# Rework of the end of the first expert pass: last block's sum split between ScalarE and TensorE, VectorE tail reordered, ScalarE and GpSimd branches restructured

A Trainium2 kernel in raw Bass, reviewed for correctness before it was run.

## The reference

~~~python
import jax, jax.numpy as jnp
from jax import lax
import numpy as np
D_MODEL = 1024
BATCH = 1
SEQ = 512
DEPTH = 1
DEC_BATCH = 8
DEC_SEQ = 1
PAST_LEN = 4096
PAGE_SIZE = 128
D_A = D_MODEL
D_B = D_MODEL
D_C = D_MODEL
K_A = 3
K_B = 31
CHUNK = 128
C_GROUPS = 8
C_HEAD = D_C // C_GROUPS
N_BRANCH = 3
SPLIT_WIDTHS = (D_A, D_A, D_A, D_B, D_B, D_C, D_C, N_BRANCH * D_MODEL)
D_IN_TOTAL = 3 * D_A + 2 * D_B + 2 * D_C + N_BRANCH * D_MODEL
N_EXPERTS = 16
N_EXPERT_GROUPS = 4
EXPERTS_PER_GROUP = N_EXPERTS // N_EXPERT_GROUPS
TOP_K = 2
D_EXPERT = D_MODEL // 2
ALPHA = (2 * DEPTH) ** 0.25
BETA = (8 * DEPTH) ** -0.25
LN_EPS = 1e-5
kernel_name = 'parallel_conv_chunkmlp_moe_decode_step'
def layer_norm(x, g, b):
    xf = x.astype(jnp.float32)
    mu = jnp.mean(xf, axis=-1, keepdims=True)
    xc = xf - mu
    var = jnp.mean(xc * xc, axis=-1, keepdims=True)
    return (xc * lax.rsqrt(var + LN_EPS) * g.astype(jnp.float32) + b.astype(jnp.float32)).astype(x.dtype)
def causal_dwconv(x_full, w):
    c = x_full.shape[-1]
    return lax.conv_general_dilated(x_full, w[:, None, :].astype(x_full.dtype), window_strides=(1,), padding='VALID',
                                    dimension_numbers=('NWC', 'WIO', 'NWC'), feature_group_count=c)
def chunk_spatial_gate(v, w_s, b_s):
    n, L, _ = v.shape
    ch = min(L, CHUNK)
    nc = -(-L // ch)
    lp = nc * ch
    if lp != L:
        v = jnp.pad(v, ((0, 0), (0, lp - L), (0, 0)))
    causal = jnp.tril(jnp.ones((ch, ch), dtype=bool))
    w = jnp.where(causal[None], w_s[:, :ch, :ch], 0).astype(v.dtype)
    vc = v.reshape(n, nc, ch, C_GROUPS, C_HEAD)
    s = jnp.einsum('gts,bcsgd->bctgd', w, vc) + jnp.swapaxes(b_s[:, :ch], 0, 1)[None, None, :, :, None].astype(v.dtype)
    return s.reshape(n, lp, D_C)[:, :L]
def token_mixer(x, ctx_a, ctx_b, w_in, conv_a_w, w_a_out, conv_b_w, conv_b_bias, norm_b_g, norm_b_b, w_b_out,
                v_norm_g, v_norm_b, w_spatial, b_spatial, w_c_out, w_o):
    z = jnp.einsum('bld,de->ble', x, w_in)
    a_bg, a_cg, a_h, b_val, b_gate, c_u, c_v, gate_pre = jnp.split(z, list(np.cumsum(SPLIT_WIDTHS)[:-1]), axis=-1)
    a_full = jnp.concatenate([ctx_a, a_cg * a_h], axis=1)
    y_a = jnp.einsum('blc,cd->bld', a_bg * causal_dwconv(a_full, conv_a_w), w_a_out)
    b_full = jnp.concatenate([ctx_b, b_val * jax.nn.sigmoid(b_gate)], axis=1)
    b_conv = causal_dwconv(b_full, conv_b_w) + conv_b_bias
    y_b = jnp.einsum('blc,cd->bld', jax.nn.silu(layer_norm(b_conv, norm_b_g, norm_b_b)), w_b_out)
    v = layer_norm(c_v, v_norm_g, v_norm_b)
    y_c = jnp.einsum('blc,cd->bld', c_u * chunk_spatial_gate(v, w_spatial, b_spatial), w_c_out)
    g_a, g_b, g_c = jnp.split(jax.nn.sigmoid(gate_pre), N_BRANCH, axis=-1)
    merged = g_a * y_a + g_b * y_b + g_c * y_c
    out = jnp.einsum('bld,de->ble', merged, w_o)
    return out, a_full[:, -(K_A - 1):], b_full[:, -(K_B - 1):], v
def moe_ffn(h, router_w, router_b, w_gate, w_up, w_down):
    n, L, d = h.shape
    t = h.reshape(n * L, d)
    logits = jnp.dot(t.astype(jnp.float32), router_w.astype(jnp.float32)) + router_b.astype(jnp.float32)
    probs = jax.nn.softmax(logits, axis=-1)
    grouped = probs.reshape(-1, N_EXPERT_GROUPS, EXPERTS_PER_GROUP)
    top_v, top_i = lax.top_k(grouped, TOP_K)
    best = jnp.argmax(jnp.sum(top_v, axis=-1), axis=-1)
    sel_v = jnp.take_along_axis(top_v, best[:, None, None], axis=1)[:, 0]
    sel_i = jnp.take_along_axis(top_i, best[:, None, None], axis=1)[:, 0] + best[:, None] * EXPERTS_PER_GROUP
    weights = sel_v / jnp.sum(sel_v, axis=-1, keepdims=True)
    gates = jnp.sum(jax.nn.one_hot(sel_i, N_EXPERTS, dtype=jnp.float32) * weights[..., None], axis=1).astype(h.dtype)
    out = jnp.zeros_like(t)
    for e in range(N_EXPERTS):
        u = jax.nn.silu(t @ w_gate[e]) * (t @ w_up[e])
        out = out + gates[:, e:e + 1] * (u @ w_down[e])
    return out.reshape(n, L, d)
def decoder_layer(x, ctx_a, ctx_b, w_in, conv_a_w, w_a_out, conv_b_w, conv_b_bias, norm_b_g, norm_b_b, w_b_out,
                  v_norm_g, v_norm_b, w_spatial, b_spatial, w_c_out, w_o, ln1_g, ln1_b, router_w, router_b,
                  expert_w_gate, expert_w_up, expert_w_down, ln2_g, ln2_b):
    m, new_a, new_b, v = token_mixer(x, ctx_a, ctx_b, w_in, conv_a_w, w_a_out, conv_b_w, conv_b_bias, norm_b_g,
                                     norm_b_b, w_b_out, v_norm_g, v_norm_b, w_spatial, b_spatial, w_c_out, w_o)
    h = layer_norm(ALPHA * x + m, ln1_g, ln1_b)
    f = moe_ffn(h, router_w, router_b, expert_w_gate, expert_w_up, expert_w_down)
    y = layer_norm(ALPHA * h + f, ln2_g, ln2_b)
    return y, new_a, new_b, v
def setup_inputs(seed: int = 0) -> dict:
    key = jax.random.key(seed)
    ks = iter(jax.random.split(key, 40))
    f32 = jnp.float32
    def nrm(shape, scale):
        return jax.random.normal(next(ks), shape, f32) * scale
    return {
        'x_prompt': nrm((BATCH, SEQ, D_MODEL), 1.0),
        'x_sample': nrm((DEC_BATCH, DEC_SEQ, D_MODEL), 1.0),
        'state_conv_a': nrm((DEPTH, DEC_BATCH, K_A - 1, D_A), 1.0),
        'state_conv_b': nrm((DEPTH, DEC_BATCH, K_B - 1, D_B), 1.0),
        'w_in': nrm((DEPTH, D_MODEL, D_IN_TOTAL), D_MODEL ** -0.5),
        'conv_a_w': nrm((DEPTH, K_A, D_A), K_A ** -0.5),
        'w_a_out': nrm((DEPTH, D_A, D_MODEL), BETA * D_A ** -0.5),
        'conv_b_w': nrm((DEPTH, K_B, D_B), K_B ** -0.5),
        'conv_b_bias': nrm((DEPTH, D_B), 0.02),
        'norm_b_g': 1.0 + nrm((DEPTH, D_B), 0.1),
        'norm_b_b': nrm((DEPTH, D_B), 0.02),
        'w_b_out': nrm((DEPTH, D_B, D_MODEL), BETA * D_B ** -0.5),
        'v_norm_g': 1.0 + nrm((DEPTH, D_C), 0.1),
        'v_norm_b': nrm((DEPTH, D_C), 0.02),
        'w_spatial': nrm((DEPTH, C_GROUPS, CHUNK, CHUNK), CHUNK ** -0.5),
        'b_spatial': 1.0 + nrm((DEPTH, C_GROUPS, CHUNK), 0.1),
        'w_c_out': nrm((DEPTH, D_C, D_MODEL), BETA * D_C ** -0.5),
        'w_o': nrm((DEPTH, D_MODEL, D_MODEL), BETA * D_MODEL ** -0.5),
        'ln1_g': 1.0 + nrm((DEPTH, D_MODEL), 0.1),
        'ln1_b': nrm((DEPTH, D_MODEL), 0.02),
        'router_w': nrm((D_MODEL, N_EXPERTS), D_MODEL ** -0.5),
        'router_b': nrm((N_EXPERTS,), 0.01),
        'expert_w_gate': nrm((DEPTH, N_EXPERTS, D_MODEL, D_EXPERT), D_MODEL ** -0.5),
        'expert_w_up': nrm((DEPTH, N_EXPERTS, D_MODEL, D_EXPERT), D_MODEL ** -0.5),
        'expert_w_down': nrm((DEPTH, N_EXPERTS, D_EXPERT, D_MODEL), BETA * D_EXPERT ** -0.5),
        'ln2_g': 1.0 + nrm((DEPTH, D_MODEL), 0.1),
        'ln2_b': nrm((DEPTH, D_MODEL), 0.02),
    }
def reference(x_prompt, x_sample, state_conv_a, state_conv_b, w_in, conv_a_w, w_a_out, conv_b_w, conv_b_bias,
              norm_b_g, norm_b_b, w_b_out, v_norm_g, v_norm_b, w_spatial, b_spatial, w_c_out, w_o, ln1_g, ln1_b,
              router_w, router_b, expert_w_gate, expert_w_up, expert_w_down, ln2_g, ln2_b):
    xp, xs = x_prompt, x_sample
    pa, pb, sa, sb, sv = [], [], [], [], []
    zero_a = jnp.zeros((xp.shape[0], K_A - 1, D_A), xp.dtype)
    zero_b = jnp.zeros((xp.shape[0], K_B - 1, D_B), xp.dtype)
    for l in range(DEPTH):
        lp = dict(w_in=w_in[l], conv_a_w=conv_a_w[l], w_a_out=w_a_out[l], conv_b_w=conv_b_w[l],
                  conv_b_bias=conv_b_bias[l], norm_b_g=norm_b_g[l], norm_b_b=norm_b_b[l], w_b_out=w_b_out[l],
                  v_norm_g=v_norm_g[l], v_norm_b=v_norm_b[l], w_spatial=w_spatial[l], b_spatial=b_spatial[l],
                  w_c_out=w_c_out[l], w_o=w_o[l], ln1_g=ln1_g[l], ln1_b=ln1_b[l], router_w=router_w,
                  router_b=router_b, expert_w_gate=expert_w_gate[l], expert_w_up=expert_w_up[l],
                  expert_w_down=expert_w_down[l], ln2_g=ln2_g[l], ln2_b=ln2_b[l])
        xp, na, nb, _ = decoder_layer(xp, zero_a, zero_b, **lp)
        pa.append(na)
        pb.append(nb)
        xs, na, nb, v = decoder_layer(xs, state_conv_a[l], state_conv_b[l], **lp)
        sa.append(na)
        sb.append(nb)
        sv.append(v)
    return (xp, xs, jnp.stack(pa), jnp.stack(pb), jnp.stack(sa), jnp.stack(sb), jnp.stack(sv))
_drawn_inputs = setup_inputs
def setup_inputs(seed=0):
    import zlib
    import numpy as np
    out = dict(_drawn_inputs(seed))
    spreads = {}
    factors = {'norm_b_b': 8.0, 'v_norm_b': 2.778, 'ln2_b': 2.816, 'conv_b_bias': 3.829}
    for name, (base, spread) in spreads.items():
        noise = np.random.default_rng([zlib.crc32(name.encode()), seed]).standard_normal(out[name].shape)
        drawn = base * np.exp(spread * noise) if base else spread * noise
        out[name] = __import__('jax').numpy.asarray(drawn.astype(out[name].dtype))
    for name, factor in factors.items():
        out[name] = (out[name] * factor).astype(out[name].dtype)
    return out
~~~

## The kernel before

This version passed the check below.

Parts that the change does not touch are left out, as marked.

~~~python
from contextlib import ExitStack, nullcontext
import concourse.bass as bass
from concourse import mybir
F32 = mybir.dt.float32
F32R = mybir.dt.float32r
BF16 = mybir.dt.bfloat16
I32 = mybir.dt.int32
ALU = mybir.AluOpType
ACT = mybir.ActivationFunctionType
AX = mybir.AxisListType
P = 128
D = 1024
KB = D // P
TP, TS = 512, 8
T = TP + TS
HALF = T // 2
NTB = 5
KA, KC = 3, 31
E, EF = 16, 512
FB = EF // P
GROUPS, PER_GROUP = 4, 4
CH = 4
CW = D * FB // CH
N_RING = 6
RING_AT = {"gate": (0, 1, 2, 3), "up": (4, 5, 0, 1), "down": (2, 3, 4, 5), "last": (0, 1, 2, 3), "gate0": (2, 3, 4, 5), "up0": (0, 1, 2, 3)}
C = 96
PASSES = -(-T // C)
TURN = [PER_GROUP * (t % GROUPS) + t // GROUPS for t in range(E)]
EARLY = E - GROUPS
ALPHA = 2.0 ** 0.25
EPS = 1e-5
A_BG, A_CG, A_H, B_VAL, B_GATE, C_U, C_V, G_A, G_B, G_C = (D * i for i in range(10))
R_CONVB, R_CONVA, R_BIAS, R_NBG, R_NBB, R_VG, R_VB, R_L1G, R_L1B, R_STA = 0, 31, 34, 35, 36, 37, 38, 39, 40, 41
NROWS = R_STA + 2 * TS
N_TAIL = 38 + 10 + TS
N_S1 = 0
N_GA = N_S1 + 6 * KB
N_U = N_GA + 2 * KB
N_GC = N_U + KB
N_GB = N_GC + 2 * KB
N_WO = N_GB + 2 * KB
N_END = N_WO + KB
ROUNDS = [("rows", 1), ("sb0", 0), ("sb1", 1), ("meanV", 0),
# ... lines 44 to 48 left out
DONE = {name: i + 1 for i, (name, _) in enumerate(ROUNDS)}
TILE = dict(ROUNDS)
BEFORE = {name: next((n for n, t in reversed(ROUNDS[:i]) if t == tile), None) for i, (name, tile) in enumerate(ROUNDS)}
# ... lines 52 to 72 left out
def build(nc, x_prompt, x_sample, state_conv_a, state_conv_b, w_in, conv_a_w, w_a_out, conv_b_w, conv_b_bias,
# ... lines 74 to 76 left out
    h_rows = nc.dram_tensor("h_rows", (T, D), F32, kind="Internal").ap()
    y_rows = nc.dram_tensor("y_rows", (PASSES * E * C, D), F32, kind="Internal").ap()
# ... lines 79 to 86 left out
    with ExitStack() as ctx:
        U = KB * T * 4
# ... lines 89 to 105 left out
        def sem(name):
            return ctx.enter_context(nc.semaphore(name))
# ... lines 108 to 128 left out
        WB = KB * EF * 4
# ... lines 130 to 140 left out
        CS = D // (P // TS)
# ... lines 142 to 217 left out
        pr = [ctx.enter_context(nc.psum_tensor(f"pr{i}", [P, 2, 512], F32)) for i in range(2)]
        work = [ctx.enter_context(nc.psum_tensor(f"work{i}", [P, 2, 512], F32)) for i in range(2)]
# ... lines 220 to 268 left out
        MATRICES = ("gate", "up", "down")
# ... lines 270 to 283 left out
        READ = {"rows": (setup_done, 1), "sb0": (setup_done, 2), "sb1": (setup_done, 3),
# ... lines 285 to 328 left out
        def _(sp):
# ... lines 330 to 376 left out
            def expert_load(ps, s, x, kind):
                view, k = views[kind]
                sp.dma_start(w_e[kind][s][:].rearrange("p (k n) -> p k n", k=k), view[:, bass.ds(x * k, k), :]).then_inc(ps.landed[kind][s], 16)
            def reload(ps, s, x, kind, t):
                sp.wait_ge(ps.done[kind], t * CH + (2 * CH if kind == "down" else CH))
                expert_load(ps, s, x, kind)
            def store(ps, e, t, row0):
                sp.wait_ge(ps.y_ready, t + 2)
                sp.dma_start(y_rows[bass.ds(e * C + row0, C), :], y_out[:]).then_inc(ps.stored, 16)
            def load_back():
                sp.dma_start(h_back[:, 0:4, :], h_rows[0:TP, :].rearrange("(b p) n -> p b n", p=P)).then_inc(back_in, 16)
                for i in range(2):
                    sp.dma_start(sh_back[:, i * (CS // 2):(i + 1) * (CS // 2)],
                                 h_rows[TP:T, :].rearrange("s (i c x) -> i s c x", i=2, x=CS // 2)[i]).then_inc(back_in, 16)
                for i, row in enumerate((ln2_g, ln2_b)):
                    sp.dma_start(ln2_rows[:, i, :], row[0].partition_broadcast(P)).then_inc(ln_in, 16)
                    for s in range(TS):
                        k = P // TS
                        sp.dma_start(sln2[s * k:(s + 1) * k, i, :], row[0].rearrange("(c f) -> c f", f=CS)).then_inc(ln_in, 16)
            def expert_pass(ps, row0, n0):
                def step(e, m, i2, expert):
                    if m <= 12:
                        reload(ps, m % 3, expert(3), "gate", e + n0)
                        reload(ps, m % 3, expert(3), "up", e + n0)
                    if m == E - 1 and ps is first:
                        sp.wait_ge(ps.done["down"], (E - 1) * CH)
                        load_back()
                    if m:
# ... lines 405 to 433 left out
            def results_out():
                for b in range(2):
                    sp.wait_ge(added, b + 1)
                    sp.dma_start(y_prompt[0, b * P:(b + 1) * P, :], y_b[:, b, :]).then_inc(fin_out[0], 16)
                sp.wait_ge(fin_ready, 1)
                sp.dma_start(y_sample[:, 0, :].rearrange("s (c f) -> (s c) f", f=CS), sy_a).then_inc(fin_out[0], 16)
                sp.wait_ge(added, 3)
                sp.dma_start(y_prompt[0, 2 * P:3 * P, :], y_b[:, 2, :]).then_inc(fin_out[0], 16)
            n_max = further_passes(sp)
            with sp.If(n_max > C):
                sp.wait_ge(first.stored, 16 * E)
                sp.wait_ge(first.half_stored, 32)
                sp.wait_ge(partial_ready, NTB)
                for b in range(4):
                    sp.wait_ge(y_b_in[b], 16)
                sp.wait_ge(end_mm, 6)
                sp.wait_ge(ln_in, 16 * 2 * (TS + 1))
                sp.sem_inc(further.stored, 16)
                with sp.Fori(0, PASSES - 1) as q:
                    for s in range(3):
                        for which in MATRICES:
                            expert_load(further, s, TURN[s], which)
# ... lines 456 to 458 left out
                sp.wait_ge(further.stored, 16 * (E * (PASSES - 1) + 1))
                sp.wait_ge(further.half_stored, 32 * (PASSES - 1))
                load_back()
                sp.sem_inc(y_read, 1)
# ... lines 463 to 470 left out
        def _(pool):
# ... lines 472 to 478 left out
            pool.memset(eps_t[:, 1:2], EPS / ALPHA ** 2)
            pool.memset(eps_t[:, 0:1], EPS).then_inc(const_ready, 1)
            def lower(slot, n):
                for h in range(2):
# ... lines 483 to 513 left out
            def gather(ps, m, t):
# ... lines 515 to 517 left out
                pool.indirect_dma_start(out=hs[:], out_offset=None, in_=h_rows,
                                        in_offset=bass.IndirectOffsetOnAxis(ap=ids[:, m % 2:m % 2 + 1], axis=0)).then_inc(ps.gathered, 16)
            def gather_second():
                pool.wait_ge(first.ids_ready, 3)
                pool.indirect_dma_start(out=hs_second[:], out_offset=None, in_=h_rows,
                                        in_offset=bass.IndirectOffsetOnAxis(ap=ids[:, 1:2], axis=0)).then_inc(second_in, 16)
            def expert_pass(ps, n0):
                gather(ps, 0, n0)
# ... lines 526 to 552 left out
            def fetch(dst, slot, landed, table, blocks=range(4)):
                for b in blocks:
                    pool.indirect_dma_start(out=dst[:, b, :], out_offset=None, in_=table,
                                            in_offset=bass.IndirectOffsetOnAxis(ap=slot[:, b:b + 1], axis=0)).then_inc(landed[b], 16)
            def fetch_samples(dst, which, landed, table):
                pool.indirect_dma_start(out=dst, out_offset=None, in_=table.rearrange("r (c f) -> (r c) f", f=CS),
                                        in_offset=bass.IndirectOffsetOnAxis(ap=s_idx[:, which:which + 1], axis=0)).then_inc(landed[4], 16)
            pool.wait_ge(slots_ready, 3)
            pool.wait_ge(first.stored, 16 * (EARLY + 1))
            pool.wait_ge(first.done["down"], (E - 1) * CH)
            fetch(y_a, slot_early, y_a_in, y_rows[0:EARLY * C, :])
            pool.wait_ge(slots_ready, 4)
            pool.wait_ge(first.stored, 16 * E)
            fetch(y_b, slot_ready, y_b_in, y_rows[0:(E - 1) * C, :], (0, 1))
            pool.wait_ge(end_dve, 3)
            fetch_samples(sy_a, 0, y_a_in, y_rows[0:EARLY * C, :])
            fetch(y_b, slot_ready, y_b_in, y_rows[0:(E - 1) * C, :], (2, 3))
            n_max = further_passes(pool)
            with pool.If(n_max > C):
                pool.wait_ge(first.stored, 16 * E)
                pool.wait_ge(first.half_stored, 32)
                with pool.Fori(0, PASSES - 1) as q:
                    expert_pass(further, q * E)
                    pool.wait_ge(further.stored, q * (16 * E) + 16 * (E + 1))
                    pool.wait_ge(further.half_stored, q * 32 + 32)
                pool.wait_ge(y_read, 1)
                fetch(y_a, slot_a, y_a_in, y_rows)
                fetch_samples(sy_a, 1, y_a_in, y_rows)
                fetch(y_b, slot_b, y_b_in, y_rows)
                fetch_samples(sy_b, 2, y_b_in, y_rows)
            with pool.Else():
                pool.wait_ge(first.half_stored, 32)
                fetch_samples(sy_b, 2, y_b_in, y_rows[0:E * C, :])
            for b in range(3):
                pool.wait_ge(std2_ready, (5, 8, 9)[b])
                pool.tensor_tensor(y_b[:, b, :], y_a[:, b, :], ln2_rows[:, 1, :], ALU.add).then_inc(added, 1)
        @block.scalar
        def _(act):
            act.sem_inc(evacuated, 2)
            def round_w(slot, use, n):
                act.wait_ge(raw_in[slot], use * 16 + 16)
                act.wait_ge(proj_done, n + 1)
                for h in range(2):
                    k = slice(h * KB // 2, (h + 1) * KB // 2)
                    act.activation(w_hi[:, slot, k], raw[:, slot, k], ACT.Copy).then_inc(w_rounded, 1)
            def evacuate(n, src, out, func=ACT.Copy):
                act.wait_ge(proj_done, n + 3)
                act.activation(out, src[:, :, 0:HALF], func).then_inc(evacuated, 1)
            def halves(ap):
                return ap.rearrange("p (h t) -> p h t", h=2)
            act.wait_ge(x_turned, 1)
            act.activation(x_hi[:, :, TP:T], pr[1][:, 0, 0:KB * TS].rearrange("p (k s) -> p k s", s=TS), ACT.Copy).then_inc(x_rounded, 1)
            for b in range(4):
                if b == 3:
                    round_w(0, 0, 0)
                act.wait_ge(x_turned, b + 2)
                act.activation(x_hi[:, :, b * P:(b + 1) * P], x_tile[b][:].rearrange("p h (k t) -> p (h k) t", t=P), ACT.Copy).then_inc(x_rounded, 1)
            def next_w(s, use, n):
                round_w(1 - s, use if s == 0 else use + 1, n + 1)
            def late_load(r):
# ... lines 613 to 621 left out
                if r == 5:
                    act.dma_start(rb[:], router_b.partition_broadcast(P)).then_inc(late_in, 16)
            def column_block(j, with_loads=False):
                for r, (out, func, g) in enumerate(((halves(ev[0][:]), ACT.Sigmoid, 1), (halves(ev[1][:]), ACT.Copy, 1),
                                                    (None, ACT.Copy, 0), (halves(ev[2][:]), ACT.Copy, 2),
# ... lines 627 to 641 left out
            def round_wo(i):
                act.wait_ge(proj_done, N_WO + i + 1)
                for h in range(2):
                    k = slice(h * KB // 2, (h + 1) * KB // 2)
                    act.wait_ge(wo_centred, KB // 2 * (h + 1))
                    act.activation(w_hi[:, i % 2, k], wo[h][:, :, i * P:(i + 1) * P], ACT.Copy).then_inc(w_rounded, 1)
            def gate_pairs(n0, m0, count, with_b=False, last=False, between=None):
                if last:
                    gate_pairs(n0, m0, count - 2)
# ... lines 651 to 680 left out
            def spread_mean():
                root("varV", 0)
                act.wait_ge(x_split, 7)
                act.wait_ge(conv_done, KB)
                act.activation(x_spread[:], rep(x_sum[:], 2, P), ACT.Copy, scale=ALPHA / D).then_inc(x_rounded, 1)
            gate_pairs(N_GA, 0, 4)
            gate_pairs(N_GA + 8, 4, 2, between=spread_mean)
            gate_pairs(N_GA + 12, 6, 2)
            act.wait_ge(round_done, DONE["meanX"])
            act.activation(x_mean[:, 0:TP], work[TILE["meanX"]][:, 0, :], ACT.Copy).then_inc(x_mean_ready, 1)
            act.activation(x_mean[:, TP:T], work[TILE["meanX"]][:, 1, 0:TS], ACT.Copy).then_inc(x_mean_ready, 1)
            for c in range(4):
                act.wait_ge(round_done, DONE[f"vt{c}"])
                act.activation(vt[:, c, :].rearrange("p (h t) -> p h t", h=2), work[TILE[f"vt{c}"]][:], ACT.Copy).then_inc(vt_ready, 1)
            act.wait_ge(round_done, DONE["tails"])
            act.activation(tails[:].rearrange("p (h t) -> p h t", h=2), work[TILE["tails"]][0:N_TAIL], ACT.Copy).then_inc(tails_ready, 1)
            root("varB", 1)
            act.wait_ge(tails_ready, 1)
# ... lines 699 to 707 left out
            for i in range(KB):
# ... lines 709 to 712 left out
                act.wait_ge(sq_ready, i + 1)
                act.activation(m[:, i, :], m[:, i, :], ACT.Copy, scale=par[:, i * NROWS + R_L1G:i * NROWS + R_L1G + 1]).then_inc(zg_ready, 1)
            def rounded_parts(ps, kind, s, use, t, free=(), last=False, chunks=range(CH), opening=False, second=False, slots=None):
                act.wait_ge(ps.landed[kind][s], use * 16 + 16)
                for i in chunks:
                    if i not in free:
                        act.wait_ge(*before_chunk(ps, "up" if slots == "up" else kind, i, t + (1 if slots == "up" else 0), last or slots == "down", second))
                    act.activation(rounded(kind, i, last, opening, slots), chunk(kind, s, i), ACT.Copy).then_inc(ps.hi[kind], 1)
            act.wait_ge(var_logits_mm, 1)
            tok_sq = pr[1][:, 0, 0:2 * NTB].rearrange("p (b c) -> p b c", c=2)
            act.activation(r_tok[:, 0:4].unsqueeze(2), tok_sq[:, 0:4, 0:1], ACT.Sqrt, bias=eps_t[:, 0:1]).then_inc(tok_std, 1)
            act.activation(r_tok[0:TS, 4:5].unsqueeze(2), tok_sq[0:TS, 4:5, 0:1], ACT.Sqrt, bias=eps_t[0:TS, 0:1]).then_inc(tok_std, 1)
            act.wait_ge(tok_std, 2)
            act.activation(agg[0:1, 0, 1:2], eps_t[0:1, 0:1], ACT.Exp)
            rounded_parts(first, "gate", 0, 0, 0, free=range(CH), chunks=(0, 1, 2), opening=True)
            rounded_parts(first, "up", 0, 0, 0, free=(0, 1), chunks=(0, 1), opening=True)
            act.wait_ge(var_logits_mm, 2)
            act.activation(lg[0:E, :].rearrange("p (h t) -> p h t", h=2), pr[0][0:E, :, 0:HALF], ACT.Copy).then_inc(lg_ready, 1)
            act.wait_ge(logits_ready, 1)
            act.activation(probs[:], probs[:], ACT.Exp).then_inc(exp_ready, 1)
            def u_in_last(ps, t, part):
                act.wait_ge(ps.u_turned, t * 2 + 1 + part)
                act.activation(u_hi_last[:, part * FB // 2:(part + 1) * FB // 2].rearrange("p f t -> p (f t)"),
                               pr[1][:, 0, part * FB // 2 * C:(part + 1) * FB // 2 * C], ACT.Copy).then_inc(ps.u_hi_ready, 1)
            def tokens_in(ps, m, t):
                act.wait_ge(ps.turned, t + 2)
                act.activation(hs_hi[:, m % 2].rearrange("p (h k) t -> p h (k t)", h=2), work[0][:, :, 0:KB // 2 * C], ACT.Copy).then_inc(ps.hs_hi_ready, 1)
            def u_in(ps, t):
                act.wait_ge(ps.u_turned, t * 2 + 2)
                act.activation(u_hi[:].rearrange("p f t -> p (f t)"), pr[1][:, 0, 0:FB * C], ACT.Copy).then_inc(ps.u_hi_ready, 2)
            def rows_out(ps, t):
                act.wait_ge(ps.done["down"], t * CH + 2 * CH)
                act.wait_ge(ps.stored, t * 16 + 16)
                act.activation(y_out[:].rearrange("p (h n) -> p h n", h=2), work[1][0:C], ACT.Copy).then_inc(ps.y_ready, 1)
            def last_gate_in(ps, t):
                act.wait_ge(ps.ids_ready, t + 2)
                act.activation(gate_parts[:], pr[1][0:C, 1, 2:5], ACT.Copy, accum_out=last_gate[:]).then_inc(ps.half_ready, 1)
            def last_rows_out(ps, t, q, row0):
                x = E - 1
                act.wait_ge(ps.half_ready, q * 3 + 1)
                for h in range(2):
                    cols = slice(h * D // 2, (h + 1) * D // 2)
                    act.wait_ge(ps.done["down"], t * CH + CH + 2 * (h + 1))
                    if ps is first:
                        act.activation(y_last_hi[:, cols], work[0][0:C, h, :], ACT.Copy, scale=last_gate[:]).then_inc(end_act, 1)
                        act.wait_ge(end_dve, 4 + h)
                    act.activation(y_last[:, cols], work[0][0:C, h, :], ACT.Copy, scale=last_gate[:]).then_inc(ps.half_ready, 1)
                    act.wait_ge(ps.half_ready, q * 3 + (h + 2))
                    act.dma_start(y_rows[bass.ds(x * C + row0, C), cols], y_last[:, cols]).then_inc(ps.half_stored, 16)
                if ps is further:
                    act.wait_ge(ps.stored, t * 16 + 16)
                    act.sem_inc(ps.y_ready, 1)
            def gate_silu(ps, t):
                act.wait_ge(ps.done["gate"], t * CH + CH)
                act.wait_ge(ps.u_ready, t * 2 + 2)
                act.activation(silu[:], pr[0][0:C, 0, :], ACT.Silu).then_inc(ps.silu_ready, 1)
            def expert_pass(ps, n0, uses, q, row0):
                if ps is further:
                    act.wait_ge(ps.done["down"], n0 * CH + CH)
                    rounded_parts(ps, "gate", 0, uses[0], n0, free=range(CH), opening=True)
                    rounded_parts(ps, "up", 0, uses[0], n0, free=(0, 1), chunks=(0, 1), opening=True)
# ... lines 774 to 809 left out
                act.wait_ge(ps.y_ready, t + 1)
                act.dma_start(y_rows[bass.ds((E - 2) * C + row0, C), :], y_out[:]).then_inc(ps.stored, 16)
                rounded_parts(ps, "down", 0, uses[0] + 5, t, last=True, chunks=(0, 1))
                if ps is first:
                    act.wait_ge(end_mm, 1)
                    act.activation(share[:], pr[1][0:C, 1, :], ACT.Copy).then_inc(end_act, 1)
                u_in_last(ps, t, 0)
                rounded_parts(ps, "down", 0, uses[0] + 5, t, last=True, chunks=(2, 3))
                u_in_last(ps, t, 1)
                last_rows_out(ps, t, q, row0)
            act.sem_inc(first.silu_ready, 1)
            act.sem_inc(first.y_ready, 1)
            act.wait_ge(h_stored, 16 * NTB)
            expert_pass(first, 0, (0, 0, 0), 0, 0)
            def deviation(b):
                s = b % 2
                act.wait_ge(var_ready, (1, 2, 4, 7)[b])
                act.activation(wide(y_b[:, b, :]), z_tile[b][:], ACT.Square, bias=agg[:, s, 1:2],
                               accum_out=agg[:, s, 2:3]).then_inc(std2_ready, 1)
                act.wait_ge(std2_ready, (1, 3, 6, 10)[b])
                act.activation(agg[:, s, 3:4], agg[:, s, 2:3], ACT.Sqrt, scale=1.0 / D, bias=eps_t[:, 1:2]).then_inc(std2_ready, 1)
            def scaled(b):
                act.wait_ge(var_ready, (3, 5, 6)[b])
                act.activation(y_a[:, b, :], y_a[:, b, :], ACT.Copy, scale=agg[:, b % 2, 3:4]).then_inc(std2_ready, 1)
            def normalised():
                deviation(0)
                deviation(1)
                act.wait_ge(var_ready, 3)
                act.activation(sz_in, sy_a, ACT.Copy).then_inc(end_act, 1)
                scaled(0)
                deviation(2)
                act.wait_ge(end_mm, 7)
                act.activation(s_agg[:, 1:2], pr[0][:, 0, 2 * CS:2 * CS + 1], ACT.Copy, scale=-1.0).then_inc(end_act, 1)
                act.wait_ge(end_act, 5)
                act.activation(sy_b, sz, ACT.Square, bias=s_agg[:, 1:2], accum_out=s_agg[:, 2:3]).then_inc(end_act, 1)
                scaled(1)
                act.wait_ge(end_mm, 8)
                act.activation(s_agg[:, 3:4], pr[0][:, 0, 2 * CS + 2:2 * CS + 3], ACT.Sqrt, bias=eps_t[:, 1:2]).then_inc(end_act, 1)
                scaled(2)
                deviation(3)
                for h in range(2):
                    act.wait_ge(fin_ready, 2 + h)
                    cols = slice(h * D // 2, (h + 1) * D // 2)
                    act.dma_start(y_prompt[0, 3 * P:4 * P, cols], y_a[:, 3, cols]).then_inc(fin_out[1], 16)
            n_max = further_passes(act)
            with act.If(n_max > C):
                act.sem_inc(further.silu_ready, 1)
                act.sem_inc(further.y_ready, 1)
                with act.Fori(0, PASSES - 1) as q:
                    expert_pass(further, q * E, (q * 6, q * 5, q * 5), q, q * (E * C) + E * C)
                act.nop()
            with act.Else():
                act.nop()
            act.activation(r_tok[0:1, 0:1], eps_t[0:1, 0:1], ACT.Sqrt)
            normalised()
        @block.tensor
        def _(pe):
            pe.sem_inc(proj_done, 2)
            pe.wait_ge(const_ready, 1)
            pe.wait_ge(xs_in, 16)
            for k in range(KB):
                mm = pe.transpose(pr[1][:, 0, k * TS:(k + 1) * TS], xs_tok[:, k * P:(k + 1) * P], ident[0:TS, 0:TS])
            mm.then_inc(x_turned, 1)
            for b in range(4):
# ... lines 874 to 1133 left out
            def expert_pass(ps, n0):
# ... lines 1135 to 1141 left out
                def step(e, m, i2, expert):
# ... lines 1143 to 1149 left out
                    if m == E - 1:
# ... lines 1151 to 1156 left out
                        if ps is first:
                            pe.wait_ge(end_dve, 1)
                            for b in range(4):
                                mm = pe.transpose(pr[1][0:C, 1, b * P:(b + 1) * P], share_tok[:, b, :], ident[:])
# ... lines 1161 to 1165 left out
                        return
                    product(ps, "gate", s, t, x_hi_t, x_lo_t, lambda h: pr[0][0:C, 0, :], 1, lo_waits=m == 0, opening=m == 0)
                    if m <= 13:
                        find_ids(ps, t + 2, m == 13)
# ... lines 1170 to 1178 left out
                if ps is first:
                    pe.wait_ge(const_ready, 6)
                    pe.wait_ge(end_dve, 2)
                    pe.wait_ge(end_act, 1)
                    pe.matmul(pr[1][:, 1, 8:13], spread[:], s_own[:], start=True, stop=True).then_inc(end_mm, 1)
                down_last(ps, t, 0, 0)
                turn_u_part(ps, t, 1)
                down_last(ps, t, 1, 0)
                down_last(ps, t, 0, 1)
                down_last(ps, t, 1, 1)
                if ps is first:
                    share_last()
            def share_last():
                def others(b):
                    for h in range(2):
                        pe.matmul(z_tile[b][:, h, :], ident[:], y_a[:, b, h * D // 2:(h + 1) * D // 2], start=True, stop=False)
                def own(b, h):
                    n = slice(b * P, (b + 1) * P)
                    cols = slice(h * D // 2, (h + 1) * D // 2)
                    for y in (y_last_hi, y_last_lo):
                        mm = pe.matmul(z_tile[b][:, h, :], share[:, n], y[:, cols], start=b == 0 and y is y_last_hi, stop=y is y_last_lo)
                    return mm
                pe.wait_ge(partial_ready, 2)
                others(1)
                for h in range(2):
                    pe.wait_ge(end_act, 2 + h)
                    pe.wait_ge(end_dve, 4 + h)
                    mm = own(0, h)
                mm.then_inc(end_mm, 1)
                own(1, 0)
                own(1, 1).then_inc(end_mm, 1)
                for b in (2, 3):
                    pe.wait_ge(partial_ready, b + 1)
                    if b == 3:
                        pe.wait_ge(first.half_ready, 3)
                    others(b)
                    own(b, 0)
                    own(b, 1).then_inc(end_mm, 1)
            pe.sem_inc(first.turned, 1)
            pe.sem_inc(first.done["down"], CH)
            pe.wait_ge(h_tok_ready, NTB)
            expert_pass(first, 0)
            def sample_means():
                pe.wait_ge(end_dve, 6)
                pe.matmul(pr[0][:, 0, 2 * CS:2 * CS + 1], block_mean[:], s_agg[:, 0:1], start=True, stop=True).then_inc(end_mm, 1)
                pe.wait_ge(end_act, 6)
                pe.matmul(pr[0][:, 0, 2 * CS + 2:2 * CS + 3], block_mean[:], s_agg[:, 2:3], start=True, stop=True).then_inc(end_mm, 1)
            n_max = further_passes(pe)
            with pe.If(n_max > C):
                pe.sem_inc(further.turned, 1)
                pe.sem_inc(further.done["down"], CH)
                pe.wait_ge(first.half_ready, 3)
                with pe.Fori(0, PASSES - 1) as q:
                    expert_pass(further, q * E)
                    pe.wait_ge(further.y_ready, q * E + (E + 1))
# ... lines 1234 to 1239 left out
        def _(dve):
# ... lines 1241 to 1473 left out
            EARLY_LOW = {1: (0,), 4: (1, 2)}
# ... lines 1475 to 1597 left out
            def expert_pass(ps, n0):
# ... lines 1599 to 1657 left out
                if ps is first:
                    dve.wait_ge(back_in, 48)
                    partial(0, 16)
                low_parts(ps, "down", 0, t, (2,), last=True)
                u_low_last(ps, t, 1)
                if ps is first:
                    spread_samples()
                low_parts(ps, "down", 0, t, (3,), last=True)
                if ps is first:
                    partial(1, 16)
                    share_low(0)
                    others_first()
                    share_low(1)
                    partial(2, 16)
                    partial(3, 16)
            s_wm = s_w2
            def find_slots():
                do(dve.tensor_tensor(t2[:], oh1[:], e_off[:], ALU.mult))
                step(dve.tensor_tensor(probs[:], oh1[:], pos[:], ALU.mult))
                step(dve.tensor_tensor(oh1[:], oh2[:], e_off[:], ALU.mult))
                step(dve.tensor_tensor(oh2[:], oh2[:], pos[:], ALU.mult))
                do(dve.tensor_reduce(s_pair[:, 0, :], t2[:], AX.X, ALU.add))
                do(dve.tensor_reduce(s_pos[:, 0, :], probs[:], AX.X, ALU.add))
                do(dve.tensor_reduce(s_pair[:, 1, :], oh1[:], AX.X, ALU.add))
# ... lines 1682 to 1721 left out
            def share_marks():
                dve.tensor_tensor(share_tok[:], rep(iota, 1, 4), posm[:, 0:4, TURN[E - 1]:TURN[E - 1] + 1].to_broadcast([P, 4, C]),
                                  ALU.is_equal).then_inc(end_dve, 1)
            def spread_samples():
                last[0] = chain
                dve.wait_ge(end_mm, 2)
                step(dve.tensor_copy(s_spread[:], pr[1][:, 1, 8:13]))
                dve.scalar_tensor_tensor(s_idx[:], s_spread[:, 0:3], float(P // TS), id_cols[:, 0, 1:2].to_broadcast([P, 3]), ALU.mult,
                                         ALU.add).then_inc(end_dve, 1)
            def others_first():
                dve.wait_ge(partial_ready, 1)
                dve.wait_ge(y_b_in[0], 16)
                do(dve.scalar_tensor_tensor(y_a[:, 0, :], y_b[:, 0, :], s_wm[:, 0:1], y_a[:, 0, :], ALU.mult, ALU.add))
            def partial(b, landed):
                dve.wait_ge(y_a_in[b], landed)
                to = y_a[:, b, :] if landed == 16 else z_tile[b][:].rearrange("p h t -> p (h t)")
                dve.scalar_tensor_tensor(plain(to), plain(y_a[:, b, :]), s_wa[:, b:b + 1], paired(h_back[:, b, :]), ALU.mult,
                                         ALU.add).then_inc(partial_ready, 1)
            def sample_partial(landed):
                dve.wait_ge(y_a_in[4], landed)
                dve.scalar_tensor_tensor(plain_s(sy_a), plain_s(sy_a), s_spread[:, 3:4], paired_s(sh_back), ALU.mult, ALU.add).then_inc(partial_ready, 1)
            def share_low(h):
                cols = slice(h * D // 2, (h + 1) * D // 2)
                dve.wait_ge(end_act, 2 + h)
                dve.scalar_tensor_tensor(y_last_lo[:, cols], work[0][0:C, h, :], last_gate[:], y_last_hi[:, cols].bitcast(F32), ALU.mult,
                                         ALU.subtract).then_inc(end_dve, 1)
            def partials_late():
                sample_partial(16)
            def partials_again():
                for b in range(4):
                    partial(b, 32)
                sample_partial(32)
                do(dve.tensor_copy(s_wm[:], s_w1[:]))
                settle()
            def results(late_partials=None):
                def summed_up(b):
                    s = b % 2
                    dve.wait_ge(y_b_in[b], 16 if late_partials else 32)
                    dve.wait_ge(end_mm, b + 3)
                    others, weight = (y_a[:, 0, :], 1.0) if late_partials and b == 0 else (y_b[:, b, :], s_wm[:, b:b + 1])
# ... lines 1762 to 1764 left out
                def normalise(b):
                    s = b % 2
                    to_var.wait(0 if b == 3 else 1)
                    out = z_tile[3][:] if b == 3 else wide(y_a[:, b, :])
                    dve.wait_ge(std2_ready, (1, 3, 6, 10)[b])
                    do(dve.scalar_tensor_tensor(out, z_tile[b][:], agg[:, s, 1:2], wide(ln2_rows[:, 0, :]), ALU.add, ALU.mult))
                    dve.wait_ge(std2_ready, (2, 4, 7, 11)[b])
                    chain.wait()
                    if b < 3:
                        do(dve.reciprocal(agg[:, s, 3:4], agg[:, s, 3:4]), to_var)
                        return
                    do(dve.reciprocal(agg[:, s, 3:4], agg[:, s, 3:4]))
                    settle()
                    for h in range(2):
                        cols = slice(h * D // 2, (h + 1) * D // 2)
                        do(dve.scalar_tensor_tensor(y_a[:, 3, cols], z_tile[3][:, h, :], agg[:, s, 3:4], ln2_rows[:, 1, cols], ALU.mult,
                                                    ALU.add), to_fin)
                last[0] = chain
                summed_up(0)
                if late_partials:
                    late_partials()
                summed_up(1)
                normalise(0)
                summed_up(2)
                dve.wait_ge(y_b_in[4], 16)
                dve.wait_ge(end_act, 4)
                dve.wait_ge(partial_ready, NTB)
                do(dve.scalar_tensor_tensor(sz, sy_b, s_spread[:, 4:5], sz_in, ALU.mult, ALU.add, accum_out=s_agg[:, 0:1]), Tally(dve, end_dve, 5))
                last[0] = chain
                normalise(1)
                normalise(2)
                summed_up(3)
                dve.wait_ge(end_act, 7)
                do(dve.scalar_tensor_tensor(sz, sz, s_agg[:, 1:2], sln2[:, 0, :], ALU.add, ALU.mult))
                do(dve.reciprocal(s_agg[:, 3:4], s_agg[:, 3:4]))
                settle()
                do(dve.scalar_tensor_tensor(sy_a, sz, s_agg[:, 3:4], sln2[:, 1, :], ALU.mult, ALU.add), to_fin)
                last[0] = chain
                normalise(3)
            dve.sem_inc(first.ids_ready, 1)
            dve.sem_inc(first.u_ready, 2)
            dve.wait_ge(const_ready, 5)
# ... lines 1807 to 1813 left out
            with dve.Else():
                dve.sem_inc(further.ids_ready, 1)
                dve.sem_inc(further.u_ready, 2)
                partials_late()
                dve.wait_ge(first.half_ready, 3)
                with dve.Fori(0, PASSES - 1) as q:
                    dve.tensor_scalar(posm[:], posm[:], -float(C), None, ALU.add).then_inc(more_posm, 1)
                    dve.wait_ge(more_posm, q + 1)
                    expert_pass(further, q * E)
                dve.wait_ge(back_in, 96)
                partials_again()
                dve.wait_ge(partial_ready, 2 * NTB)
                dve.wait_ge(ln_in, 2 * 16 * 2 * (TS + 1))
                results()
_INS = ['x_prompt', 'x_sample', 'state_conv_a', 'state_conv_b', 'w_in', 'conv_a_w', 'w_a_out', 'conv_b_w', 'conv_b_bias',
        'norm_b_g', 'norm_b_b', 'w_b_out', 'v_norm_g', 'v_norm_b', 'w_spatial', 'b_spatial', 'w_c_out', 'w_o', 'ln1_g', 'ln1_b',
        'router_w', 'router_b', 'expert_w_gate', 'expert_w_up', 'expert_w_down', 'ln2_g', 'ln2_b']
_OUTS = [(1, 512, 1024), (8, 1, 1024), (1, 1, 2, 1024), (1, 1, 30, 1024), (1, 8, 2, 1024), (1, 8, 30, 1024), (1, 8, 1, 1024)]
def kernel(**inputs):
    import numpy as _np
    import concourse.bacc as _bacc
# ... lines 1835 to 1838 left out
    for name in _INS:
        a = _np.ascontiguousarray(inputs[name])
        arrays[f"in_{name}_dram"] = a
        args.append(nc.dram_tensor(f"in_{name}_dram", a.shape, _mybir.dt.from_np(a.dtype), kind="ExternalInput").ap())
    for i, shape in enumerate(_OUTS):
        args.append(nc.dram_tensor(f"out_{i}_dram", shape, _mybir.dt.float32, kind="ExternalOutput").ap())
# ... lines 1845 to 1848 left out
~~~

## The change

The change shortens the tail between the last expert and the second layer norm. Token block 3 no longer needs a VectorE partial sum. ScalarE scales its fetched expert rows in place, and TensorE adds the residual rows straight from `h_back` into the accumulation of `z_tile[3]`. VectorE produces both low halves of the last expert's rows first, and block 2's partial sum moves behind the first two block sums. ScalarE reads the pass count early, and the common single-pass branch comes first on ScalarE and GpSimd.

~~~diff
--- before.py
+++ after.py
@@ -442,9 +442,9 @@
             n_max = further_passes(sp)
             with sp.If(n_max > C):
                 sp.wait_ge(first.stored, 16 * E)
                 sp.wait_ge(first.half_stored, 32)
-                sp.wait_ge(partial_ready, NTB)
+                sp.wait_ge(partial_ready, NTB - 1)
                 for b in range(4):
                     sp.wait_ge(y_b_in[b], 16)
                 sp.wait_ge(end_mm, 6)
                 sp.wait_ge(ln_in, 16 * 2 * (TS + 1))
@@ -566,10 +566,18 @@
             fetch(y_b, slot_ready, y_b_in, y_rows[0:(E - 1) * C, :], (0, 1))
             pool.wait_ge(end_dve, 3)
             fetch_samples(sy_a, 0, y_a_in, y_rows[0:EARLY * C, :])
             fetch(y_b, slot_ready, y_b_in, y_rows[0:(E - 1) * C, :], (2, 3))
+            def add_rows():
+                for b in range(3):
+                    pool.wait_ge(std2_ready, (5, 8, 9)[b])
+                    pool.tensor_tensor(y_b[:, b, :], y_a[:, b, :], ln2_rows[:, 1, :], ALU.add).then_inc(added, 1)
             n_max = further_passes(pool)
-            with pool.If(n_max > C):
+            with pool.If(n_max < C + 1):
+                pool.wait_ge(first.half_stored, 32)
+                fetch_samples(sy_b, 2, y_b_in, y_rows[0:E * C, :])
+                add_rows()
+            with pool.Else():
                 pool.wait_ge(first.stored, 16 * E)
                 pool.wait_ge(first.half_stored, 32)
                 with pool.Fori(0, PASSES - 1) as q:
                     expert_pass(further, q * E)
@@ -579,14 +587,9 @@
                 fetch(y_a, slot_a, y_a_in, y_rows)
                 fetch_samples(sy_a, 1, y_a_in, y_rows)
                 fetch(y_b, slot_b, y_b_in, y_rows)
                 fetch_samples(sy_b, 2, y_b_in, y_rows)
-            with pool.Else():
-                pool.wait_ge(first.half_stored, 32)
-                fetch_samples(sy_b, 2, y_b_in, y_rows[0:E * C, :])
-            for b in range(3):
-                pool.wait_ge(std2_ready, (5, 8, 9)[b])
-                pool.tensor_tensor(y_b[:, b, :], y_a[:, b, :], ln2_rows[:, 1, :], ALU.add).then_inc(added, 1)
+                add_rows()
         @block.scalar
         def _(act):
             act.sem_inc(evacuated, 2)
             def round_w(slot, use, n):
@@ -749,17 +752,24 @@
                 act.activation(gate_parts[:], pr[1][0:C, 1, 2:5], ACT.Copy, accum_out=last_gate[:]).then_inc(ps.half_ready, 1)
             def last_rows_out(ps, t, q, row0):
                 x = E - 1
                 act.wait_ge(ps.half_ready, q * 3 + 1)
+                half = lambda h: slice(h * D // 2, (h + 1) * D // 2)
+                if ps is first:
+                    for h in range(2):
+                        act.wait_ge(ps.done["down"], t * CH + CH + 2 * (h + 1))
+                        act.activation(y_last_hi[:, half(h)], work[0][0:C, h, :], ACT.Copy, scale=last_gate[:]).then_inc(end_act, 1)
                 for h in range(2):
-                    cols = slice(h * D // 2, (h + 1) * D // 2)
+                    if ps is first:
+                        act.wait_ge(end_dve, 4 + h)
                     act.wait_ge(ps.done["down"], t * CH + CH + 2 * (h + 1))
-                    if ps is first:
-                        act.activation(y_last_hi[:, cols], work[0][0:C, h, :], ACT.Copy, scale=last_gate[:]).then_inc(end_act, 1)
-                        act.wait_ge(end_dve, 4 + h)
-                    act.activation(y_last[:, cols], work[0][0:C, h, :], ACT.Copy, scale=last_gate[:]).then_inc(ps.half_ready, 1)
+                    act.activation(y_last[:, half(h)], work[0][0:C, h, :], ACT.Copy, scale=last_gate[:]).then_inc(ps.half_ready, 1)
                     act.wait_ge(ps.half_ready, q * 3 + (h + 2))
-                    act.dma_start(y_rows[bass.ds(x * C + row0, C), cols], y_last[:, cols]).then_inc(ps.half_stored, 16)
+                    act.dma_start(y_rows[bass.ds(x * C + row0, C), half(h)], y_last[:, half(h)]).then_inc(ps.half_stored, 16)
+                if ps is first:
+                    act.wait_ge(slots_ready, 4)
+                    act.wait_ge(y_a_in[3], 16)
+                    act.activation(y_a[:, 3, :], y_a[:, 3, :], ACT.Copy, scale=s_wa[:, 3:4]).then_inc(end_act, 1)
                 if ps is further:
                     act.wait_ge(ps.stored, t * 16 + 16)
                     act.sem_inc(ps.y_ready, 1)
             def gate_silu(ps, t):
@@ -819,8 +829,9 @@
                 last_rows_out(ps, t, q, row0)
             act.sem_inc(first.silu_ready, 1)
             act.sem_inc(first.y_ready, 1)
             act.wait_ge(h_stored, 16 * NTB)
+            n_max = further_passes(act)
             expert_pass(first, 0, (0, 0, 0), 0, 0)
             def deviation(b):
                 s = b % 2
                 act.wait_ge(var_ready, (1, 2, 4, 7)[b])
@@ -839,9 +850,9 @@
                 scaled(0)
                 deviation(2)
                 act.wait_ge(end_mm, 7)
                 act.activation(s_agg[:, 1:2], pr[0][:, 0, 2 * CS:2 * CS + 1], ACT.Copy, scale=-1.0).then_inc(end_act, 1)
-                act.wait_ge(end_act, 5)
+                act.wait_ge(end_act, 6)
                 act.activation(sy_b, sz, ACT.Square, bias=s_agg[:, 1:2], accum_out=s_agg[:, 2:3]).then_inc(end_act, 1)
                 scaled(1)
                 act.wait_ge(end_mm, 8)
                 act.activation(s_agg[:, 3:4], pr[0][:, 0, 2 * CS + 2:2 * CS + 3], ACT.Sqrt, bias=eps_t[:, 1:2]).then_inc(end_act, 1)
@@ -850,19 +861,20 @@
                 for h in range(2):
                     act.wait_ge(fin_ready, 2 + h)
                     cols = slice(h * D // 2, (h + 1) * D // 2)
                     act.dma_start(y_prompt[0, 3 * P:4 * P, cols], y_a[:, 3, cols]).then_inc(fin_out[1], 16)
-            n_max = further_passes(act)
-            with act.If(n_max > C):
+            def finish():
+                act.activation(r_tok[0:1, 0:1], eps_t[0:1, 0:1], ACT.Sqrt)
+                normalised()
+            with act.If(n_max < C + 1):
+                finish()
+            with act.Else():
                 act.sem_inc(further.silu_ready, 1)
                 act.sem_inc(further.y_ready, 1)
                 with act.Fori(0, PASSES - 1) as q:
                     expert_pass(further, q * E, (q * 6, q * 5, q * 5), q, q * (E * C) + E * C)
                 act.nop()
-            with act.Else():
-                act.nop()
-            act.activation(r_tok[0:1, 0:1], eps_t[0:1, 0:1], ACT.Sqrt)
-            normalised()
+                finish()
         @block.tensor
         def _(pe):
             pe.sem_inc(proj_done, 2)
             pe.wait_ge(const_ready, 1)
@@ -1188,11 +1200,11 @@
                 down_last(ps, t, 1, 1)
                 if ps is first:
                     share_last()
             def share_last():
-                def others(b):
+                def others(b, begin=True):
                     for h in range(2):
-                        pe.matmul(z_tile[b][:, h, :], ident[:], y_a[:, b, h * D // 2:(h + 1) * D // 2], start=True, stop=False)
+                        pe.matmul(z_tile[b][:, h, :], ident[:], y_a[:, b, h * D // 2:(h + 1) * D // 2], start=begin, stop=False)
                 def own(b, h):
                     n = slice(b * P, (b + 1) * P)
                     cols = slice(h * D // 2, (h + 1) * D // 2)
                     for y in (y_last_hi, y_last_lo):
@@ -1206,13 +1218,18 @@
                     mm = own(0, h)
                 mm.then_inc(end_mm, 1)
                 own(1, 0)
                 own(1, 1).then_inc(end_mm, 1)
+                pe.wait_ge(first.half_ready, 3)
+                pe.wait_ge(back_in, 48)
+                by_pair = h_back[:, 3, :].rearrange("p (i g) -> p g i", i=2)
+                for h in range(2):
+                    pe.matmul(z_tile[3][:, h, :].rearrange("p (g i) -> p g i", i=2), ident[:], by_pair[:, h * D // 4:(h + 1) * D // 4, :], start=True, stop=False)
+                pe.wait_ge(end_act, 4)
+                others(3, False)
+                pe.wait_ge(partial_ready, 3)
+                others(2)
                 for b in (2, 3):
-                    pe.wait_ge(partial_ready, b + 1)
-                    if b == 3:
-                        pe.wait_ge(first.half_ready, 3)
-                    others(b)
                     own(b, 0)
                     own(b, 1).then_inc(end_mm, 1)
             pe.sem_inc(first.turned, 1)
             pe.sem_inc(first.done["down"], CH)
@@ -1220,9 +1237,9 @@
             expert_pass(first, 0)
             def sample_means():
                 pe.wait_ge(end_dve, 6)
                 pe.matmul(pr[0][:, 0, 2 * CS:2 * CS + 1], block_mean[:], s_agg[:, 0:1], start=True, stop=True).then_inc(end_mm, 1)
-                pe.wait_ge(end_act, 6)
+                pe.wait_ge(end_act, 7)
                 pe.matmul(pr[0][:, 0, 2 * CS + 2:2 * CS + 3], block_mean[:], s_agg[:, 2:3], start=True, stop=True).then_inc(end_mm, 1)
             n_max = further_passes(pe)
             with pe.If(n_max > C):
                 pe.sem_inc(further.turned, 1)
@@ -1665,12 +1682,10 @@
                 low_parts(ps, "down", 0, t, (3,), last=True)
                 if ps is first:
                     partial(1, 16)
                     share_low(0)
+                    share_low(1)
                     others_first()
-                    share_low(1)
-                    partial(2, 16)
-                    partial(3, 16)
             s_wm = s_w2
             def find_slots():
                 do(dve.tensor_tensor(t2[:], oh1[:], e_off[:], ALU.mult))
                 step(dve.tensor_tensor(probs[:], oh1[:], pos[:], ALU.mult))
@@ -1745,8 +1760,9 @@
                 dve.wait_ge(end_act, 2 + h)
                 dve.scalar_tensor_tensor(y_last_lo[:, cols], work[0][0:C, h, :], last_gate[:], y_last_hi[:, cols].bitcast(F32), ALU.mult,
                                          ALU.subtract).then_inc(end_dve, 1)
             def partials_late():
+                partial(2, 16)
                 sample_partial(16)
             def partials_again():
                 for b in range(4):
                     partial(b, 32)
@@ -1780,22 +1796,22 @@
                         do(dve.scalar_tensor_tensor(y_a[:, 3, cols], z_tile[3][:, h, :], agg[:, s, 3:4], ln2_rows[:, 1, cols], ALU.mult,
                                                     ALU.add), to_fin)
                 last[0] = chain
                 summed_up(0)
+                summed_up(1)
                 if late_partials:
                     late_partials()
-                summed_up(1)
                 normalise(0)
                 summed_up(2)
                 dve.wait_ge(y_b_in[4], 16)
-                dve.wait_ge(end_act, 4)
-                dve.wait_ge(partial_ready, NTB)
+                dve.wait_ge(end_act, 5)
+                dve.wait_ge(partial_ready, NTB - 1)
                 do(dve.scalar_tensor_tensor(sz, sy_b, s_spread[:, 4:5], sz_in, ALU.mult, ALU.add, accum_out=s_agg[:, 0:1]), Tally(dve, end_dve, 5))
                 last[0] = chain
                 normalise(1)
                 normalise(2)
                 summed_up(3)
-                dve.wait_ge(end_act, 7)
+                dve.wait_ge(end_act, 8)
                 do(dve.scalar_tensor_tensor(sz, sz, s_agg[:, 1:2], sln2[:, 0, :], ALU.add, ALU.mult))
                 do(dve.reciprocal(s_agg[:, 3:4], s_agg[:, 3:4]))
                 settle()
                 do(dve.scalar_tensor_tensor(sy_a, sz, s_agg[:, 3:4], sln2[:, 1, :], ALU.mult, ALU.add), to_fin)
@@ -1821,9 +1837,9 @@
                     dve.wait_ge(more_posm, q + 1)
                     expert_pass(further, q * E)
                 dve.wait_ge(back_in, 96)
                 partials_again()
-                dve.wait_ge(partial_ready, 2 * NTB)
+                dve.wait_ge(partial_ready, 2 * NTB - 1)
                 dve.wait_ge(ln_in, 2 * 16 * 2 * (TS + 1))
                 results()
 _INS = ['x_prompt', 'x_sample', 'state_conv_a', 'state_conv_b', 'w_in', 'conv_a_w', 'w_a_out', 'conv_b_w', 'conv_b_bias',
         'norm_b_g', 'norm_b_b', 'w_b_out', 'v_norm_g', 'v_norm_b', 'w_spatial', 'b_spatial', 'w_c_out', 'w_o', 'ln1_g', 'ln1_b',
~~~

## The check

The check is the build for the chip, then a run in the instruction-level simulator with its race detector on. The run must end, and the outputs must be finite and agree with the reference within bounds. The ways it can end:

A. it passes
B. a data race: two accesses to the same memory (SBUF, PSUM or DRAM) that nothing orders, a PSUM bank conflict among them
C. a semaphore race: a wait that different increments can meet, or an increment or clear that is not ordered with a wait and can change what the wait sees
D. deadlock or hang: instructions wait on each other for ever, whether the build finds the cycle, the simulator stops, or the run times out
E. NaN or inf turns up in an output or on the way
F. wrong values: finite, but they differ from the reference by more than the check allows
G. a read of memory that was never written or still holds another tile's data, or an access out of bounds
H. the build refuses the kernel: no space, an operand or instruction that the hardware rules do not allow, or a check of the builder such as low-precision accumulation
I. the chip stops the program with an error

## The review, before the run

**Semaphore counts**
- `end_act` is now 1 share, 2 and 3 `y_last_hi`, 4 the `y_a[:, 3]` scale, 5 `sz_in`, 6 mean, 7 Square, 8 Sqrt. The visible waits match: `share_low` and `own(0)` 2+h, PE 4, DVE 5, ACT 6, `sample_means` 7, DVE 8.
- `partial_ready` in the first pass is blocks 0, 1, 2 and samples, so 4 = `NTB - 1`. `partials_again` adds 5, giving 9 = `2 * NTB - 1`. Both waits agree.
- `var_ready` keeps its order: sums 0 and 1, reciprocal 0, sum 2, reciprocals 1 and 2, sum 3. `std2_ready` and `end_mm` are unchanged.

**Deadlock**
- PE waits for `partial_ready` 3 only after `end_mm` 4. DVE needs `end_mm` 3 and 4 before `partials_late`, so there is no cycle.
- ACT's new waits, `slots_ready` 4 and `y_a_in[3]` 16, depend on nothing ACT does later.
- `further_passes(act)` now precedes `expert_pass(first, ...)`. This hangs if the count is computed inside the DVE's expert pass behind work needing ACT. That code is not shown.

**Block 3**
- `z_tile[3]` appears to reuse `work[0]`. PE has waited for `end_dve` 5 and `first.half_ready` 3, so both readers are finished.
- The residual matmul uses `start=True`, then `others(3, False)` and `own(3)` accumulate. Each half fills its own bank.
- `by_pair` maps column i·512+g to 2g+i. This agrees with the sample load's `(i c x)` split, and half h takes g from 256h to 256h+255.
- `back_in` 48 orders the `h_back` load and `end_act` 4 orders the scale. In the multi-pass case SP waits for `end_mm` 6 before `h_back` or `y_a` is refilled.
- `s_wa` is safe if it is written before `slots_ready` 4, which cannot be seen here.

**Last rows**
- ACT reads bank h=1 while DVE reads h=0, and ACT then waits for `end_dve` 4+h before rereading. No bank is shared.

**Least trusted: `y_a[:, 0, :]` between `others_first` and `summed_up(0)`**

Both run on VectorE. `others_first` writes `y_a[:, 0, :]` through `do(...)`, which counts on the chain. `summed_up(0)` reads it as `others` under `late_partials and b == 0`. Its visible waits are `y_b_in[0]` and `end_mm` 3.

Before the change the DVE order was `share_low(0)`, `others_first`, `share_low(1)`. PE's second `own(0, h)` waits for `end_dve` 5, the completion of `share_low(1)`. So `end_mm` 3 implied that `others_first` had finished.

The new order is `share_low(0)`, `share_low(1)`, `others_first`. `end_dve` 5 now fires before `others_first` starts, so `end_mm` 3 says nothing about it. `partial(2, 16)` and `partial(3, 16)`, which used to stand in between, are gone too. The write and its reader are now adjacent datapath instructions, apart from waits and a branch.

The Trainium skill's "VectorE: DVE Perf Modes" says the drain does not make a same-engine read-after-write safe without a semaphore or an intervening op. The kernel treats it that way: `others_first` itself waits for `partial_ready` 1, and `partials_again` ends in `settle()`.

`last[0] = chain` is not a wait by its look. Only a wait that covers `others_first`, or an explicit drain, in the few unseen lines of `summed_up`, or just before `results`, would close this. The explicit `settle()` in `partials_again` suggests that `summed_up` has none at its start.

**Other points**
- Build: the three-dimensional moving operand matches its output shape, and the total is 512 columns.
- Numerics: the same products and sums are formed, only accumulated in PSUM.

Chances: A 0.35, B 0.46, C 0.02, D 0.10, E 0.01, F 0.02, G 0.01, H 0.02, I 0.01.

Forecast: B

## The result

The version failed with a data race.

~~~text
RaceCondition: Single-core race (core 0)
READ(y_a_93) without proper synchronization with prior op WRITE(y_a_93) which is DVE instruction #962, but this READ is only synchronized with DVE instructions through #961.
Prior Instruction I-10628 : DVE TensorScalarPtr wait:S[y_b_in0]>=16 out=[dt.float32@y_a_93_set:[[5120, 128], [1, 1024]]] in=[dt.float32@y_b_96_set:[[5120, 128], [1, 1024]], dt.float32@s3_150_set:[[5, 128], [1, 1]], dt.float32@y_a_93_set:[[5120, 128], [1, 1024]]] op0=AluOpType.mult reverse0=False op1=AluOpType.add reverse1=False apply_transpose=False is_tensor_scalar_addr=False is_scalar_tensor_tensor=True is_tensor_tensor_scan=False negate_second_output=False  update:S[dve_chain]++1
Current Instruction I-10644 : DVE TensorScalarPtr wait:S[end_mm]>=3 out=[dt.float32@pr0_set:[[1024, 128], [1, 1024]], dt.float32@agg_189_set:[[8, 128], [1, 1]]] in=[dt.float32@y_a_93_set:[[5120, 128], [1, 1024]], 1, dt.float32@pr0_set:[[1024, 128], [1, 1024]]] op0=AluOpType.mult reverse0=False op1=AluOpType.add reverse1=False apply_transpose=False is_tensor_scalar_addr=False is_scalar_tensor_tensor=True is_tensor_tensor_scan=False negate_second_output=False  update:S[dve_chain]++1
~~~

## The repair

A later version passed the same check. Against the failing version:

~~~diff
--- before.py
+++ after.py
@@ -1740,19 +1740,19 @@
             def spread_samples():
                 last[0] = chain
                 dve.wait_ge(end_mm, 2)
                 step(dve.tensor_copy(s_spread[:], pr[1][:, 1, 8:13]))
                 dve.scalar_tensor_tensor(s_idx[:], s_spread[:, 0:3], float(P // TS), id_cols[:, 0, 1:2].to_broadcast([P, 3]), ALU.mult,
                                          ALU.add).then_inc(end_dve, 1)
             def others_first():
                 dve.wait_ge(partial_ready, 1)
                 dve.wait_ge(y_b_in[0], 16)
-                do(dve.scalar_tensor_tensor(y_a[:, 0, :], y_b[:, 0, :], s_wm[:, 0:1], y_a[:, 0, :], ALU.mult, ALU.add))
+                step(dve.scalar_tensor_tensor(y_a[:, 0, :], y_b[:, 0, :], s_wm[:, 0:1], y_a[:, 0, :], ALU.mult, ALU.add))
             def partial(b, landed):
                 dve.wait_ge(y_a_in[b], landed)
                 to = y_a[:, b, :] if landed == 16 else z_tile[b][:].rearrange("p h t -> p (h t)")
                 dve.scalar_tensor_tensor(plain(to), plain(y_a[:, b, :]), s_wa[:, b:b + 1], paired(h_back[:, b, :]), ALU.mult,
                                          ALU.add).then_inc(partial_ready, 1)
             def sample_partial(landed):
                 dve.wait_ge(y_a_in[4], landed)
                 dve.scalar_tensor_tensor(plain_s(sy_a), plain_s(sy_a), s_spread[:, 3:4], paired_s(sh_back), ALU.mult, ALU.add).then_inc(partial_ready, 1)
             def share_low(h):
~~~

## Why

The fault is a read-after-write on VectorE with nothing between the two instructions that waits for the write. `others_first` writes `y_a[:, 0, :]` in place from `y_b[:, 0, :]`, `s_wm[:, 0:1]` and its own old value. `summed_up(0)` then reads the same 1024 columns through `others, weight = (y_a[:, 0, :], 1.0) if late_partials and b == 0 else ...`.

The message names exactly these two. I-10628 waits for `S[y_b_in0]>=16`, writes `y_a_93` and counts on `dve_chain`. I-10644 waits for `S[end_mm]>=3`, reads `y_a_93` with scalar 1 and writes `pr0` with an accumulator output in `agg_189`. That is `dve.wait_ge(end_mm, b + 3)` with b = 0.

Before the change the order was `share_low(0)`, `others_first`, `share_low(1)`. `share_low` ends in `.then_inc(end_dve, 1)`, and the two calls raise `end_dve` to 4 and 5. TensorE runs `pe.wait_ge(end_dve, 4 + h)` before each `own(0, h)`, and the increment after h = 1 brings `end_mm` to 3.

So `end_mm` 3 implied `end_dve` 5, which implied that `share_low(1)` and every earlier VectorE instruction had finished, `others_first` among them. That path through TensorE was the only visible ordering for the later read, and nothing in the printed code marked it as such.

The change moved `share_low(1)` in front of `others_first`. Now `end_dve` 5 can arrive, TensorE can run both halves of `own(0, h)` and `end_mm` can reach 3 while `others_first` is still writing.

The message's numbers fit: the write is DVE instruction #962, and the read is synchronized only through #961. By code order the compute instruction in front of `others_first` is now `share_low(1)`, so #961 is most likely that one. The message does not name it.

The move of `partial(2, 16)` and the removal of `partial(3, 16)` took away the other instructions that stood between writer and reader. They waited for `y_a_in`, not for this write. The new TensorE sequence for block 3, the `end_act` renumbering and the branch changes on ScalarE and GpSimd do not touch this pair. The repair leaves them all as they are, and the repaired version passes.

The repair changes one word: `do(...)` around the `others_first` instruction becomes `step(...)`. The bodies of both helpers are left out, but their uses show the difference. In `spread_samples`, `step(dve.tensor_copy(s_spread[:], ...))` is followed directly by an instruction that reads `s_spread`. In `find_slots`, `step` closes an instruction just before the next one overwrites what it read.

So `step` evidently issues the instruction and then has VectorE wait for its own chain count, where `do` only counts. After it, `summed_up(0)` cannot issue before the write to `y_a[:, 0, :]` has completed. This orders the real accesses and does not merely quiet the checker.

The evidence does not show the exact code of `step`, nor which of the left-out lines in `summed_up` could have held a wait; the message shows that none covered this write. Returning to the old order `share_low(0)`, `others_first`, `share_low(1)` should also restore the ordering, at the cost of delaying the second low half. That is not run.

## On a chip

The hazard is of a real kind: the Trainium skill's page on VectorE performance modes says the drain does not make a same-engine read-after-write safe, and reports stale reads for a per-partition scalar and for the tail of a just-written tile. Here the reader walks all 1024 columns in the order in which they were written, a pattern that page does not report, so stale sums in block 0 are possible by the rule but no chip run is shown.

## The review in hindsight

The review named the failing pair and the letter. The step that decided it was to ask what `end_mm` 3 had implied before the move and what it implies after: "`end_dve` 5 now fires before `others_first` starts, so `end_mm` 3 says nothing about it."

It then checked the remaining candidates for an ordering. It saw that `do` only counts on the chain, that `last[0] = chain` is no wait, and that `partials_again` needs an explicit `settle()` for the same purpose. It stated openly that a wait in the unseen lines of `summed_up` could still close the gap, and it left A at 0.35. The tool message shows that there was no such wait.

The counts of `end_act` and `partial_ready`, and the block 3 path, were reported safe, the last on the condition that `s_wa` is written before `slots_ready` 4. The repaired version keeps them unchanged and passes.

## What to carry to other kernels

When instructions on one engine are reordered, list for each moved instruction every later reader and the semaphore that orders it, including orderings that run through another engine. An increment on a later instruction may be the only thing that covers an earlier one, and moving that instruction in front of the earlier one silently drops the cover. Adjacent VectorE instructions where the second reads what the first wrote need a wait on the first one's completion; program order is not that wait.
